# A change to a kernel

A Trainium2 kernel in Tile. Each change is traced through the code before it is run; then its result is given, and at the end why.

## The inputs

From the reference program:

~~~python
D_MODEL = 1024
BATCH = 1
SEQ = 512
DEPTH = 1
D_MIX = D_MODEL
HEAD_DIM = 64
D_ATTN = D_MIX // 2
N_HEADS = D_ATTN // HEAD_DIM
D_CONV = D_MIX - D_ATTN
D_IN = 3 * D_ATTN + 2 * D_CONV
CONV_WIDTH = 31
DILATED_BRANCHES = ((128, 1), (512, 4), (2048, 16))
ATTN_BLOCK = 128
N_GROUPS = 4
EXPERTS_PER_GROUP = 8
N_EXPERTS = N_GROUPS * EXPERTS_PER_GROUP
TOP_K_INNER = 2
D_EXPERT = D_MODEL // 2
MOE_BLOCK = 256
NORM_EPS = 1e-6
N_MOD = 6
CHUNK = 64
Q_BLOCK = 128
N_META = 16
SB_HEADS = 8
SB_HEAD_DIM = 64
GLA_HEADS = 4
GLA_HEAD_DK = 128
GLA_HEAD_DV = 256
GATE_RANK = 16
GATE_TAU = 16.0
D_FF = 2816
CONV_W = 3
N_BRANCHES = 2
EPS = 1e-6
SB_WIDTH = SB_HEADS * SB_HEAD_DIM
GLA_K_WIDTH = GLA_HEADS * GLA_HEAD_DK
GLA_V_WIDTH = GLA_HEADS * GLA_HEAD_DV
IN_WIDTHS = (SB_WIDTH, SB_WIDTH, SB_WIDTH, GLA_K_WIDTH, GLA_K_WIDTH, GLA_V_WIDTH, GLA_V_WIDTH, GATE_RANK, N_BRANCHES * D_MODEL)
_drawn_inputs = setup_inputs
def setup_inputs(seed=0):
    out = dict(first_inputs(seed))
    for name, value in second_inputs(seed + 1).items():
        if name != "x":
            out[name + "_2"] = value
    return out
def setup_inputs(seed=0):
    import zlib
    import numpy as np
    out = dict(_drawn_inputs(seed))
    spreads = {}
    factors = {'b_mod': 2.709,
     'g_norm1': 5.246,
     'conv_b': 8.0,
     'conv_ln_g': 7.401,
     'conv_ln_b': 7.242,
     'g_norm2': 3.135,
     'b_router_group': 8.0,
     'b_router_expert': 7.546,
     'gla_head_norm_2': 4.907,
     'norm_mix_post_2': 3.483,
     'norm_ffn_pre_2': 3.2,
     'conv_b_2': 5.098,
     'norm_ffn_post_2': 4.93}
    for name, (base, spread) in spreads.items():
        noise = np.random.default_rng([zlib.crc32(name.encode()), seed]).standard_normal(out[name].shape)
        drawn = base * np.exp(spread * noise) if base else spread * noise
        out[name] = __import__('jax').numpy.asarray(drawn.astype(out[name].dtype))
    for name, factor in factors.items():
        out[name] = (out[name] * factor).astype(out[name].dtype)
    return out
~~~

## The kernel

This version passes the check below. Parts that the changes do not touch are left out, as marked.

~~~python
import math
from contextlib import ExitStack
import numpy as np
import concourse.bass as bass
import concourse.tile as tile
import concourse.bacc as bacc
from concourse import mybir
from concourse.bass_utils import run_bass_kernel_spmd
F32 = mybir.dt.float32
F32R = mybir.dt.float32r
I32 = mybir.dt.int32
AF = mybir.ActivationFunctionType
OP = mybir.AluOpType
# ... lines 14 to 16 left out
P = 128
T = 512
D = 1024
KD = D // P
# ... lines 21 to 24 left out
NE = 32
DE = 512
COLS = [
    ("b_mod", 48), ("g_norm1", 8), ("w_router", 8 * 36), ("conv_b", 4), ("conv_ln_g", 4), ("conv_ln_b", 4),
    ("conv_w", 4 * 31), ("g_norm2", 8), ("c", 8),
    ("g_final", 8), ("norm_mix_pre", 8), ("b_gk", 4), ("gla_head_norm", 2),
# ... lines 31 to 37 left out
NCOL1 = COFF["g_final"][0]
# ... lines 39 to 41 left out
def pack_inputs(a):
    f = lambda n: np.asarray(a[n])
    parts = {
# ... lines 45 to 47 left out
        "g_norm2": col(f("g_norm2")), "g_final": col(f("g_final")),
# ... lines 49 to 68 left out
    R = lambda a0, n: range(a0, a0 + n * P, P)
# ... lines 70 to 128 left out
def block2_constants():
# ... lines 130 to 138 left out
    rst = np.ones((P, L), np.float32)
# ... lines 140 to 146 left out
    live = [[t, dt, g] for g, t, dt in gens]
# ... lines 148 to 161 left out
def build(nc, tc, I, out, dbg=None):
    with ExitStack() as ctx:
        _build(ctx, nc, tc, I, out, dbg or {})
def _build(ctx, nc, tc, I, out, dbg):
    mm = nc.tensor.matmul
# ... lines 167 to 174 left out
    def flat(t):
        return t.rearrange("p a b -> p (a b)")
# ... lines 177 to 179 left out
    const = ctx.enter_context(tc.tile_pool(name="const", bufs=1))
    X = ExitStack()
    xp = X.enter_context(tc.tile_pool(name="X", bufs=1, side="right"))
# ... lines 183 to 218 left out
                t = ring[0].tile([P, 2048], F32, name="raw", tag="raw", bufs=ring[1])
# ... lines 220 to 264 left out
        mm(ps, lh, rh, start=first, stop=False)
        mm(ps, lh, rl, start=False, stop=False)
        mm(ps, ll, rh, start=False, stop=last)
    H2 = ExitStack()
    h2p = H2.enter_context(tc.tile_pool(name="H2", bufs=1, side="right"))
    A = ExitStack()
    big = A.enter_context(tc.tile_pool(name="A", bufs=1, side="right"))
# ... lines 272 to 274 left out
    def cc(name, i=0, n=1):
        o = COFF[name][0] + i
        return cpk1[:, o:o + n] if o < NCOL1 else cpk2[:, o - NCOL1:o - NCOL1 + n]
    xt2 = [xp.tile([P, 4, L], F32, name=f"x{h}") for h in range(2)]
    hT = [t[:, i, :] for t in xt2 for i in range(4)]
    xT = [t[:, NM:] for t in hT]
    ident = const.tile([P, P], F32, name="ident")
    ones = const.tile([P, P], F32, name="ones")
    nc.vector.memset(ones, 1.0)
# ... lines 284 to 297 left out
    NOV = 2 * T // (CAP + 1)
    raw0 = ctx.enter_context(tc.tile_pool(name="raw0", bufs=2))
    raw1 = ctx.enter_context(tc.tile_pool(name="raw1", bufs=2))
# ... lines 301 to 312 left out
    castp = A.enter_context(tc.tile_pool(name="cast", bufs=1, side="right"))
    A1 = ExitStack()
    early = A1.enter_context(tc.tile_pool(name="A1", bufs=1))
    PA = ExitStack()
    pp = PA.enter_context(tc.tile_pool(name="psumA", bufs=1, space=PSUM))
# ... lines 318 to 322 left out
    for h in range(2):
        mm(pc[:, h, :], ones[0:1, :], c1[:, h * 512:(h + 1) * 512], start=True, stop=True)
    act(crow_h2, flat(pc), AF.Silu)
    ccol = early.tile([P, KD], F32, name="ccol")
    act(ccol, cc("c", 0, KD), AF.Silu)
    ccols = early.tile([P, KD, 32], F32, name="ccols")
    for k in range(KD):
        nc.gpsimd.tensor_scalar(ccols[:, k, :], ones[:, 0:32], ccol[:, k:k + 1], None, OP.mult)
# ... lines 331 to 384 left out
    for before, p in zip([None, *items], [*items, None]):
# ... lines 386 to 417 left out
    nc.gpsimd.tensor_tensor(gfp, cc("g_final", 0, 8), cc("norm_mix_pre", 0, 8), OP.mult)
# ... lines 419 to 423 left out
    def mod_gen():
        crow = crow_h2
        for n, (j, h) in enumerate(mod_order):
# ... lines 427 to 443 left out
            if n == 20:
                crow = flat(u)[:, :D]
# ... lines 446 to 448 left out
            tt(modc[:, c:c + 2], macc[:, c:c + 2], cc("b_mod", c, 2), OP.add)
# ... lines 450 to 452 left out
    def mod_columns():
        for ps, ev, c in rows_of:
# ... lines 455 to 458 left out
            tt(modc[:, c:c + 2], ps[:, 256:260:2], cc("b_mod", c, 2), OP.add)
# ... lines 460 to 462 left out
    for k in range(KD):
# ... lines 464 to 469 left out
        mm(pss[g, :], ones[:, 0:32], sq, start=(k < 4), stop=(k >= 4), skip_group_check=True)
    with tc.high_priority(offset=100):
        ev = big.tile([P, T], F32, name="ev", tag="sq", bufs=2)
        act(ev, pss, AF.Copy)
        mm(pst, ones, ev, start=True, stop=True)
# ... lines 475 to 484 left out
    def normed1(k0):
        next(mod)
        next(mod)
        stt(a1[:, k0:k0 + 2], modc[:, 8 + k0:10 + k0], 1.0, cc("g_norm1", k0, 2), OP.add, OP.mult)
# ... lines 489 to 540 left out
    def conv_gen():
        for m in range(4):
            for j in range(31 if m < 3 else 31 - NPT):
                src = u[:, m, 2 + j:2 + j + T]
                w = cc("conv_w", m * 31 + j)
                if j == 0:
                    ts(y[:, m, :], src, w, cc("conv_b", m), OP.mult, OP.add)
# ... lines 548 to 552 left out
        with tc.high_priority(offset=-300):
# ... lines 554 to 646 left out
    wr = lambda k: cc("w_router", 36 * k, 36)
# ... lines 648 to 651 left out
    nc.gpsimd.tensor_tensor(shr, cc("w_router", 0, KD * 36).rearrange("p (k n) -> p k n", n=36),
# ... lines 653 to 656 left out
    for k in range(KD):
        mm(ps[:, :36], ones, shr[:, k, :], start=(k == 0), stop=False)
    mm(ps[:, :36], ones[0:1, :], brow, start=False, stop=True)
    act(cbc, ps[:, :36], AF.Copy)
    A1.close()
    B = ExitStack()
    raw2 = B.enter_context(tc.tile_pool(name="raw2", bufs=6))
    ws.add_pool(raw2, 6, nmoe - 4)
    a2 = const.tile([P, KD], F32, name="a2")
    stt(a2, modc[:, 32:40], 1.0, cc("g_norm2", 0, 8), OP.add, OP.mult)
# ... lines 667 to 683 left out
    def router(st):
# ... lines 685 to 688 left out
        mm(plg[0][0:64, :], cc("w_router", 36 * m, 64), xs, start=(m == 0), stop=(m == KD - 1), skip_group_check=True)
        mm(plg[1][64:128, :], ones[:, 0:64], sq, start=(m == 0), stop=(m == KD - 1), skip_group_check=True)
# ... lines 691 to 707 left out
    def conv_norm():
        ps = p1("psl")
        for m in range(4):
            mm(ps, ones, y[:, m, :], start=(m == 0), stop=(m == 3))
        yield
        with tc.high_priority(offset=PCN):
# ... lines 714 to 717 left out
        with tc.high_priority(offset=PCN):
            tc.keep_in_program_order(nc.scalar.preload_act_table_set("natural_log_exp_and_others"))
            for m in range(4):
                sq = big.tile([P, T], F32, name="sqc", tag=("sq", "t512")[m % 2], bufs=2)
                act(sq, y[:, m, :], AF.Square)
                mm(ps2, ones, sq, start=(m == 0), stop=(m == 3))
# ... lines 724 to 728 left out
        with tc.high_priority(offset=PCN):
            for m in range(4):
                tt(y[:, m, :], y[:, m, :], r, OP.mult)
                act(y[:, m, :], y[:, m, :], AF.Silu, bias=cc("conv_ln_b", m), scale=cc("conv_ln_g", m))
# ... lines 733 to 735 left out
    def pe_taps():
        ps = p1("pyt")
        for i in range(NPT):
# ... lines 739 to 741 left out
            act(dg[:, i % 2, :], ident, AF.Copy, scale=cc("conv_w", 93 + j))
            mm(ps, dg[:, i % 2, :], u[:, 3, 2 + j:2 + j + T], start=(i == 0), stop=(i == NPT - 1))
        with tc.high_priority(offset=PCN):
            tt(y[:, 3, :], ps, y[:, 3, :], OP.add)
    cn = conv_norm()
    for m in range(6):
        if m == 3:
            pe_taps()
            nc.gpsimd.tensor_copy(flat(u)[:, :D], crow_h2)
# ... lines 751 to 758 left out
    for a in range(2):
        mt = big.tile([P, T], F32, name="mt", tag="t512", bufs=2)[:, :4 * NM].rearrange("p (k t) -> p k t", t=NM)
        act(mt, xt2[a][:, :, 0:NM], AF.Square)
        for k in range(4):
            mm(pm[:, :NM], ones, mt[:, k, :], start=(a == 0 and k == 0), stop=(a == 1 and k == 3))
    act(r1m, pm[:, :NM], AF.Sqrt, bias=epsb, scale=1.0 / D)
    nc.vector.reciprocal(r1m, r1m)
    for k in range(KD):
        nc.gpsimd.tensor_tensor(mnm[:, k, :], hT[k][:, 0:NM], r1m, OP.mult)
        nc.gpsimd.tensor_scalar(mnm[:, k, :], mnm[:, k, :], cc("norm_mix_pre", k), None, OP.mult)
# ... lines 769 to 787 left out
    with tc.high_priority(offset=50):
# ... lines 789 to 797 left out
    A.close()
    raw3 = B.enter_context(tc.tile_pool(name="raw3", bufs=5))
    ws.add_pool(raw3, 5, nmoe)
    M = ExitStack()
    mp = M.enter_context(tc.tile_pool(name="M", bufs=1, side="right"))
    ep = B.enter_context(tc.tile_pool(name="E", bufs=2))
    Q = ExitStack()
    rp = Q.enter_context(tc.tile_pool(name="R", bufs=1))
    lg = rp.tile([P, 4, 36], F32, name="lg")
    tt(lg, plg[:, :, 0:36], r4.to_broadcast([P, 4, 36]), OP.mult)
    PA.close()
    PB = ExitStack()
    pp = PB.enter_context(tc.tile_pool(name="psumB", bufs=1, space=PSUM))
# ... lines 811 to 813 left out
    FB = NPR + 2
    NB = FB + NOV
    sid = mp.tile([P, 2, 4], F32, name="sid")
    tsl = mp.tile([P, NB], F32, name="tsl")
    wsl = mp.tile([P, NB], F32, name="wsl")
# ... lines 819 to 821 left out
    h2h = wide(mp, "h2h", "h2h", F32R)[1]
    h2h = [h2h[:, i] for i in range(4)]
    hs2 = [[ep.tile([P, D], F32, name="h2s", tag="x", bufs=3)] for _ in range(3)]
    hs2.append([ep.tile([P, DE], F32, name="h2s", tag=t, bufs=1) for t in ("hs", "hT")])
    for i in range(4):
        act(h2h[i], h2[i], AF.Copy, scale=r4[:, i])
# ... lines 828 to 841 left out
    def scratch(tag, n, *shape):
        t = (rp if n < DE else ep).tile([P, n], F32, name=tag, tag=tag, bufs=1)[:, :math.prod(shape)]
        names = "abcd"[:len(shape)]
        return t.rearrange(f"p ({' '.join(names)}) -> p {' '.join(names)}", **dict(zip(names[1:], shape[1:])))
# ... lines 846 to 860 left out
    eg, es = scratch("s1", 256, 4, 4, 8), sm(4, 8)
# ... lines 862 to 875 left out
    trr = ep.tile([P, 4, 256], F32R, name="trr", tag="oh", bufs=1)
    trlr, onesr = trr[:, 0, 0:P], trr[:, 0, P:2 * P]
    nc.gpsimd.tensor_copy(trlr, trl)
    nc.gpsimd.tensor_copy(onesr, ones)
    psk = pms("psk")
    mm(psk[:, :P], trlr, flat(ohs), start=True, stop=False)
    for i in range(3):
        mm(psk[:, (i + 1) * NE:P], onesr, ohs[:, i:i + 1, :].to_broadcast([P, 3 - i, NE]), start=False, stop=(i == 2))
    rk = psk[:, :P].rearrange("p (i e) -> p i e", e=NE)
    low_rows(0)
    by_tile = lambda v: v[:, None, :].to_broadcast([P, 4, NE])
    def slots_to(dst, q):
        t = scratch("s1", 256, 2, 4, NE)
        tt(t, oh, q[:, None].to_broadcast([P, 2, 4, NE]), OP.mult)
        nc.vector.reduce_sum(dst, t, axis=AX.X)
    q = sm(4, NE)
    ts(q, rk, CAP - 0.5, 8.0 * T, OP.is_ge, OP.mult)
    tt(q, q, by_tile(e64), OP.add)
    tt(q, q, rk, OP.add)
    slots_to(sid0, q)
    def slots():
        tc.keep_in_program_order(nc.vector.reduce_sum(tot, ohs.bitcast(F32).rearrange("p i e -> p e i"), axis=AX.X))
        cn = pms("pcn")[:, :NE]
        mm(cn, ones, tot, start=True, stop=True)
        key, hot, c1, c2, pos, cap, base, t, d, nb, g = [sm(NE) for _ in range(11)]
        def best(oh, k):
            mx = sm(1)
            red(mx, k, axis=AX.X, op=OP.max)
            ts(oh, k, mx, None, OP.is_equal)
        def trade(oh, place):
            at, to = sm(1), sm(1)
            tt(t, oh, pos, OP.mult)
            nc.vector.reduce_sum(at, t, axis=AX.X)
            ts(at, at, float(place), None, OP.subtract)
            ts(to, at, -1.0, None, OP.mult)
            ts(t, pos, float(place), None, OP.is_equal)
            stt(pos, t, at, pos, OP.mult, OP.add)
            stt(pos, oh, to, pos, OP.mult, OP.add)
        stt(key, cn, float(NE), cand, OP.mult, OP.add)
        best(hot, key)
        stt(key, cn, -float(NE), cand, OP.mult, OP.add)
        stt(key, hot, -1.0e5, key, OP.mult, OP.add)
        best(c1, key)
        stt(key, c1, -1.0e5, key, OP.mult, OP.add)
        best(c2, key)
        copy(pos, iota[:, :NE])
        for oh_, place in ((hot, 2 * NPR), (c1, NE - 2), (c2, NE - 1)):
            trade(oh_, place)
        ts(cap, hot, float(CAP), float(CAP), OP.mult, OP.add)
        tt(t, c1, c2, OP.add)
        stt(cap, t, -float(CAP // 2), cap, OP.mult, OP.add)
        ts(t, pos, 2 * NPR + 0.5, float(CAP), OP.is_ge, OP.mult)
        stt(base, pos, float(CAP), t, OP.mult, OP.add)
        ts(t, pos, NE - 1.5, -float(CAP // 2), OP.is_ge, OP.mult)
        tt(base, base, t, OP.add)
        tt(d, cn, cap, OP.subtract)
        nbc = scratch("hs", DE, NE, 4)
        tt(nbc, bc(d, 4), thr[:, None, :].to_broadcast([P, NE, 4]), OP.is_ge)
        nc.vector.reduce_sum(nb, nbc, axis=AX.X)
        nc.vector.tensor_tensor_scan(cs, ones[:, :NE], nb, 0.0, OP.mult, OP.add)
        tt(g, cs, nb, OP.subtract)
        ts(g, g, 128.0, float(FB * P), OP.mult, OP.add)
        tt(g, g, cap, OP.subtract)
        tt(g, g, base, OP.subtract)
        tt(q, rk, by_tile(cap), OP.is_ge)
        tt(q, q, by_tile(g), OP.mult)
        tt(q, q, by_tile(base), OP.add)
        tt(q, q, rk, OP.add)
        slots_to(sid, q)
        eo = sm(NOV + 1 + NE)
        for n, tag in enumerate(("hs", "hT")):
            at = scratch(tag, DE, NE // 2, NE)
            tt(at, iota[:, n * NE // 2:][:, :NE // 2, None].to_broadcast([P, NE // 2, NE]),
               pos[:, None, :].to_broadcast([P, NE // 2, NE]), OP.is_equal)
            tt(at, at, io(NE, NE // 2), OP.mult)
            nc.vector.reduce_sum(eo[:, NOV + 1 + n * NE // 2:][:, :NE // 2], at, axis=AX.X)
        cmp_ = scratch("hs", DE, NOV, NE)
        tt(cmp_, iota[:, 0:NOV][:, :, None].to_broadcast([P, NOV, NE]),
           cs[:, None, :].to_broadcast([P, NOV, NE]), OP.is_ge)
        nc.vector.reduce_sum(eo[:, 0:NOV], cmp_, axis=AX.X)
        ts(eo[:, 0:NOV], eo[:, 0:NOV], float(NE - 1), None, OP.min)
        copy(eo[:, NOV:NOV + 1], cs[:, NE - 1:NE])
        copy(ovf, eo)
# ... lines 959 to 965 stand in the diff
        act(ge, gd, AF.Exp)
        nc.vector.reduce_sum(pg, ge, axis=AX.X)
        nc.vector.reciprocal(pg, pg)
        tc.keep_in_program_order(tt(ex, v2, v1, OP.subtract))
        act(ex, ex, AF.Exp)
        ts(den, ex, 1.0, None, OP.add)
        nc.vector.reciprocal(den, den)
        tt(wk[0], den, pg, OP.mult)
        tt(wk[1], wk[0], ex, OP.mult)
        pstab = pms("pstab")
        for k in range(2):
            blk, pos, c = sm(4), sm(4), scratch("s1", 256, 4, NB - 1)
            tc.keep_in_program_order(stt(c, io(NB - 1), 128.0, bc(sid[:, k, :], NB - 1), OP.mult, OP.subtract))
            ts(c, c, -127.5, None, OP.is_le)
            nc.vector.reduce_sum(blk, c, axis=AX.X)
            stt(pos, blk, -128.0, sid[:, k, :], OP.mult, OP.add)
            vv = scratch(("hs", "hT")[k], DE, 4, 3, NB)
            tt(vv[:, :, 0, :], io(NB), bc(blk, NB), OP.is_equal)
            tt(vv[:, :, 1, :], vv[:, :, 0, :], bc(tok, NB), OP.mult)
            tt(vv[:, :, 2, :], vv[:, :, 0, :], bc(wk[k], NB), OP.mult)
            for i in range(4):
                po = rp.tile([P, P], F32, name="po", tag="po", bufs=3)
                ts(po, iota[:, :P], pos[:, i:i + 1], None, OP.is_equal)
                mm(pstab[:, :3 * NB], po, flat(vv[:, i]), start=(k == 0 and i == 0), stop=(k == 1 and i == 3))
        t = sm(NB)
        ts(t, pstab[:, :NB], 1000.0, -1000.0, OP.mult, OP.add)
        tt(tsl, pstab[:, NB:2 * NB], t, OP.add)
        copy(wsl, pstab[:, 2 * NB:3 * NB])
    fixed = [False]
    def fix(i):
        return tc.keep_in_program_order(i) if fixed[0] else i
    def gather(base, n, sid, banks=()):
        x = [ep.tile([P, KD, P], F32, name="x", tag="x", bufs=3) for _ in range(n)]
        return x, gather_steps(base, x, sid, list(banks))
    def slots_of(base, x, sid):
        n = len(x) * P
        oh = ep.tile([P, 4, 256], F32R, name="oh", tag="oh", bufs=1)
        if base == 0.0:
            sp = sid
        else:
            sp = ep.tile([P, 2, 4], F32, name="sp", tag="sp")
            tc.keep_in_program_order(ts(sp, sid, base, None, OP.subtract))
        for i in range(4):
            ts(oh[:, i, :n], iota[:, :n], sp[:, 0, i:i + 1], None, OP.is_equal)
            stt(oh[:, i, :n], iota[:, :n], sp[:, 1, i:i + 1], oh[:, i, :n].bitcast(F32), OP.is_equal, OP.add)
            if i % 2:
                yield oh
    def rows_out(x):
        def out(k, ps):
            for b in range(len(x)):
                act(x[b][:, k, :], ps[:, b * P:(b + 1) * P], AF.Identity, bias=sh2(k))
                ts(x[b][:, k + 1, :], ps[:, 256 + b * P:][:, :P], sh2(k + 1), None, OP.add)
        return out
    def row_products(ps, oh, n, k, parts, tiles=range(4)):
        for i in tiles:
            for w in parts:
                fix(mm(ps[k // 2][:, k % 2 * 256:][:, :n], w[i][:, k * P:(k + 1) * P], oh[:, i, :n],
                       start=(i == 0 and w is h2h and k % 2 == 0), stop=(i == 3 and w is h2l and k % 2 == 1),
                       skip_group_check=True))
    def gather_steps(base, x, sid, banks):
        n, out = len(x) * P, rows_out(x)
        for oh in slots_of(base, x, sid):
            yield
        def products(k, parts, tiles=range(4)):
            row_products(ps, oh, n, k, parts, tiles)
        late, ps = None, {}
        done = len(banks)
        if done:
            ps = {k: b("psg") for k, b in enumerate(banks)}
            for i in range(4):
                for k in range(KD):
                    products(k, [h2h], [i])
        for k in range(KD):
            if k // 2 not in ps:
                ps[k // 2] = pms("psg")
            products(k, [h2l] if done else [h2h, h2l])
            if late is not None and k % 2 == 0:
                out(late, ps[late // 2])
            late = k - 1
            yield
        out(late, ps[late // 2])
        yield
    def run(g):
        for _ in g:
            pass
    def both(ps, l, w, i, first, last):
        for b in range(2):
            s = slice(CAP * b, CAP * b + CAP)
            fix(mm(ps[s, :], l[:, s], w[:, 2 * b + i, :], start=first, stop=last, skip_group_check=True))
    def three(ps, l, ws3, i, first, last):
        for g in range(4):
            s = slice(32 * g, 32 * g + 32)
            fix(mm(ps[s, :], l[:, s], ws3[max(g - 1, 0)][:, i, :], start=first, stop=last, skip_group_check=True))
    def gate_up(x, ps, p=None):
        one = p == HOT
        for k in range(KD):
            if p == TRI:
                if k % 4 == 0:
                    w = ws.several(3, 512)
                three(ps, x[:, k, :], w, k % 4, k == 0, k == KD - 1)
                yield
                continue
            if k % (4 if one else 2) == 0:
                w = ws.nxt(512)
            if one:
                fix(mm(ps, x[:, k, :], w[:, k % 4, :], start=(k == 0), stop=(k == KD - 1)))
            else:
                both(ps, x[:, k, :], w, k % 2, k == 0, k == KD - 1)
            yield
    def hidden_T(hs):
        pt = pms("pht")
        for k in range(4):
            fix(transpose(pt[:, k * P:(k + 1) * P], hs[:, k * P:(k + 1) * P], ident))
        return pt
    def hidden(pt, t=None):
        if t is None:
            t = ep.tile([P, 4, P], F32, name="hT", tag="hT", bufs=1)
        act(flat(t), pt, AF.Copy)
        return t
    def down(t, psd, p=None):
        one = p == HOT
        for k in range(4):
# ... lines 1088 to 1094 left out
            if k % 2 == 0 or not one:
                w = ws.nxt(512)
            for n in range(2):
                if one:
                    fix(mm(psd[n], t[:, k, :], w[:, k % 2 * 2 + n, :], start=(k == 0), stop=(k == 3)))
                else:
                    both(psd[n], t[:, k, :], w, n, k == 0, k == 3)
                yield
    def weighted(psd, w, spare=False):
        yh, yl = [(ep.tile([P, D], F32R, name="yx", tag="x", bufs=3) if spare else
                   yp.tile([P, D], F32R, name=n, tag=n)) for n in ("yh", "yl")]
        for n in range(2):
            s = slice(n * 512, (n + 1) * 512)
            act(yh[:, s], psd[n], AF.Copy, scale=w)
            stt(yl[:, s], psd[n], w, yh[:, s].bitcast(F32), OP.mult, OP.subtract)
        return yh, yl
    def slots_T(t, spare=False):
        o = ep.tile([P, T], F32R, name="ohT", tag="hT", bufs=1) if spare else yp.tile([P, T], F32R, name="ohT", tag="ohT")
        tc.keep_in_program_order(ts(o, iota, t, None, OP.is_equal))
        return o
    class RowSums:
        def __init__(self, ps):
            self.pss, self.bank, self.pend = ps("pss"), ps, []
        def ready(self, m):
            if m % 2 == 0:
                if m:
                    self.add()
                self.sq = ep.tile([P, KD, P], F32, name="sq", tag="x", bufs=3).rearrange("p (a k) n -> p a (k n)", a=2)
            act(self.sq[:, m % 2, :], xT[m], AF.Square)
            self.pend.append((m, self.sq[:, m % 2, :]))
        def add(self):
            for m, sq in self.pend:
                for n, w in enumerate((ones[:, 0:32], g2r[:, m, :])):
                    g = m % 2 * 2 + n
                    mm(self.pss[32 * g:32 * g + 32, :], w, sq, start=(m < 2), stop=(m >= 6), skip_group_check=True)
            self.pend = []
        def done(self):
            ev = ep.tile([P, DE], F32, name="ev", tag="hs", bufs=1)
            act(ev, self.pss, AF.Copy)
            s12 = self.bank("ps12")[:, :8].rearrange("p (i n) -> p i n", n=2)
            for i in range(4):
                mm(s12[:, i, :], ev[:, i * P:(i + 1) * P], sel, start=True, stop=True)
            r0, r1, r2 = [rs_[:, n, 1:5] for n in range(3)]
            act(r0, s12[:, :, 0], AF.Sqrt, bias=epsb, scale=1.0 / D)
            nc.vector.reciprocal(r0, r0)
            tt(r1, r0, r0, OP.mult)
            tt(r1, r1, s12[:, :, 1], OP.mult)
            act(r1, r1, AF.Sqrt, bias=epsb, scale=1.0 / D)
            nc.vector.reciprocal(r1, r1)
            tt(r2, r0, r1, OP.mult)
    def scatter(rows, o, bank, ready=lambda m: None):
        yh, yl = rows
        def add(m, ps):
            stt(xT[m], ps, gt2(m), xT[m], OP.mult, OP.add)
            ready(m)
        late = None
        for m in range(KD):
            ps = bank("psx")
            s = slice(m * P, (m + 1) * P)
            fix(mm(ps, yh[:, s], o, start=True, stop=False))
            fix(mm(ps, yl[:, s], o, start=False, stop=True))
            if late:
                add(*late)
            late = m, ps
            yield
        add(*late)
    side, xs = [], {}
    hs = {}
    nothing = lambda: (None for _ in range(8))
    def advance():
        for g in list(side):
            if next(g, g) is g:
                side.remove(g)
    def start_gather(p, sid, banks=()):
        n = 2
        x, g = gather(float(p * P), n, sid, banks)
        xs.update({p + i: x[i] for i in range(n)})
        side.append(g)
    start_gather(0, sid0, (pms, pms, pms, pdn))
    for n in range(7):
# ... lines 1175 to 1186 stand in the diff
        xs.update({p + i: x[i] for i in range(n)})
        *_, oh = slots_of(float(p * P), x, sid)
        yield
        out = rows_out(x)
        for k0 in (0, 4):
            ps = {k // 2: pms("psg") for k in (k0, k0 + 2)}
            for k in range(k0, k0 + 4):
                row_products(ps, oh, n * P, k, [h2h, h2l])
            for k in (k0, k0 + 2):
                out(k, ps[k // 2])
            yield
    def steps(g, n):
        for _ in range(n):
            next(g)
            advance()
    def close_item(q):
        tt(hs[q], hs[q], pu[q], OP.mult)
# ... lines 1204 to 1209 stand in the diff
        if q is not None:
            close_item(q)
        if nx not in xs:
            rest = pick(nx - nx % 2)
            next(rest)
        pg[p] = pgu("pgu")
        g = gate_up(xs[p], pg[p], p)
        steps(g, 4)
        if q is not None:
            pt = hidden_T(hs.pop(q))
            t = hidden(pt)
        if rest:
            next(rest)
        steps(g, 4)
        hs[p] = ep.tile([P, DE], F32, name="hs", tag="hs", bufs=1)
        act(hs[p], pg[p], AF.Silu)
        late = nothing()
        if q is not None:
            psd = [pdn("pdn"), pdn("pdn")]
            steps(down(t, psd, q), 8)
            o = slots_T(tsl[:, q:q + 1])
            late = scatter(weighted(psd, wsl[:, q:q + 1]), o, pms)
        if rest:
            next(rest)
        pu[p] = pgu("pgu")
        g = gate_up(xs[p], pu[p], p)
        for _ in range(2):
            steps(g, 4)
            for _ in range(4):
                next(late)
        run(late)
    q = items[-1]
    close_item(q)
    t = hidden(hidden_T(hs.pop(q)))
    fixed[0] = False
    psd = [pdn("pdn"), pdn("pdn")]
    o_last = slots_T(tsl[:, q:q + 1])
    run(down(t, psd))
    last = weighted(psd, wsl[:, q:q + 1])
    n_over = nc.values_load(ovf[0:1, NOV:NOV + 1], min_val=0, max_val=NOV)
    main = ws
    with tc.For_i(0, n_over, 1) as o:
        cols = ep.tile([P, 3], F32, name="cols")
        copy(cols[:, 0:1], ovb[:, bass.ds(o, 1)])
        copy(cols[:, 1:2], tsl[:, bass.ds(o + FB, 1)])
        copy(cols[:, 2:3], wsl[:, bass.ds(o + FB, 1)])
        e = nc.sync.value_load(ovf[0:1, bass.ds(o, 1)], min_val=0, max_val=NE - 1)
        ws = Stream([(I["w_moe"][bass.ds(e, 1), i, :, :].rearrange("a p n -> (a p) n"), (2048,), False)
                     for i in range(6)])
        ws.add_pool(raw2, 6)
        (x,), g = gather(cols[:, 0:1], 1, sid)
        run(g)
        pgo = [pgu("pg"), pgu("pu")]
        for h in range(2):
            run(gate_up(x, pgo[h], HOT))
        ho = ep.tile([P, DE], F32, name="hs", tag="hs", bufs=1)
        act(ho, pgo[0], AF.Silu)
        tt(ho, ho, pgo[1], OP.mult)
        t = hidden(hidden_T(ho), ep.tile([P, KD, P], F32, name="x", tag="x", bufs=3)[:, :4])
        pdo = [pdn("pdn"), pdn("pdn")]
        run(down(t, pdo, HOT))
        run(scatter(weighted(pdo, cols[:, 2:3], True), slots_T(cols[:, 1:2], True), pms))
    ws = main
    PB.close()
    PB = ExitStack()
    pp = PB.enter_context(tc.tile_pool(name="psumB2", bufs=1, space=PSUM))
    pns, psx, pdn, pvv = pb("ns", 1), pb("sx", 2), pb("dn", 2), pb("vv", 3)
    tc.keep_in_program_order(nc.scalar.preload_act_table_set("sqrt_and_others"))
    class Halves:
        def tile(self, shape, dt, name, tag, bufs):
            if tag == "whi":
                self.t = raw1.tile([P, 2048], dt, name="wsplit", tag="raw", bufs=2)
            return self.t[:, :1024] if tag == "whi" else self.t[:, 1024:]
    ws.pool, ws.rc, ws.rings, ws.lo = Halves(), 2, ws.rings[:1], tt
    ws.rings[0][3], ws.pin = len(plan), nmoe + 1
    ws.hold_at(nmoe + 2)
    ws.load()
    ws.cast(ws.i + 2)
    uh = wide(mp, "uh", "h2h", F32R)[0]
    ult, _ = halves("ul", F32R)
# ... lines 1290 to 1295 left out
    shift = ep.tile([P, DE], F32, name="shift", tag="hT", bufs=1)[:, :256]
# ... lines 1297 to 1306 left out
        raw = []
# ... lines 1308 to 1335 left out
    def spread(r, bank):
        dg = flat(ep.tile([P, KD, P], F32, name="dg", tag="x", bufs=3))[:, :T]
# ... lines 1338 to 1340 left out
        mm(ps, ones, dg, start=True, stop=True)
# ... lines 1342 to 1369 left out
    B.close()
    HP = ctx.enter_context(tc.tile_pool(name="H", bufs=1))
# ... lines 1372 to 1381 left out
    def psum_pool(name, n1, n2):
        st = ExitStack()
        pool = st.enter_context(tc.tile_pool(name=name, bufs=1, space=PSUM))
# ... lines 1385 to 1413 left out
    E = ((O5, NM + T // 2), (NM + T // 2, L))
    def part(ap, a):
        return ap[:, E[a][0]:E[a][1]]
    class Sums:
# ... lines 1418 to 1422 left out
        def flush(self, a, last=True):
            for sq in self.pend[a]:
                mm(self.ps[a], ones, part(sq, a), start=(self.n[a] == 0), stop=last)
# ... lines 1426 to 1443 left out
    for k in range(KD):
        stt(xT[k], xT[k], cc("g_final", k), rsf, OP.mult, OP.mult)
    dr = ctx.enter_context(tc.tile_pool(name="dram", bufs=1, space=DRAM))
# ... lines 1447 to 1449 left out
    M.close()
    H2.close()
    X.close()
    C = ExitStack()
    cp = C.enter_context(tc.tile_pool(name="C", bufs=1, side="right"))
# ... lines 1455 to 1482 left out
    sp_ = SB.enter_context(tc.tile_pool(name="SB", bufs=1, side="right"))
# ... lines 1484 to 1501 left out
    PB.close()
# ... lines 1503 to 1509 left out
    def decay(m):
        t, g = t5("ga"), t5("gg")
        for a in range(2):
# ... lines 1513 to 1515 left out
            act(t[:, s], ps, AF.Abs, bias=cc("b_gk", m))
            ts(g[:, s], ps, cc("b_gk", m), 0.0, OP.add, OP.min)
# ... lines 1518 to 1641 left out
    def sb_meta():
# ... lines 1643 to 1665 left out
        po = p1("psm")
        for h in range(8):
            b, hp = h % 2, h // 2
            mm(po[64 * b:64 * b + 64, hp * NM:(hp + 1) * NM], sv[:NM, 0, h * 64:(h + 1) * 64],
               z[:, (4 * b + hp) * NM:(4 * b + hp + 1) * NM], start=True, stop=True)
        copy(sbT[:, :, 0:NM], po[:, :4 * NM].rearrange("p (a t) -> p a t", t=NM))
# ... lines 1672 to 1708 left out
        slot = (7 * g + li) % 4
# ... lines 1710 to 1734 left out
    PS.close()
# ... lines 1736 to 1739 left out
    SB.close()
    GT = ExitStack()
    gp = GT.enter_context(tc.tile_pool(name="GT", bufs=1, side="right"))
# ... lines 1743 to 1763 left out
    def rec_gen():
        for c in range(5):
            n = P if c < 4 else NM
            if c < 4:
# ... lines 1768 to 1771 left out
                act(flat(kt), pt, AF.Copy)
# ... lines 1773 to 1775 left out
            for g in range(2):
                ps = p1("po")
# ... lines 1778 to 1809 left out
    GT.close()
    C.close()
    C = ExitStack()
    cp = C.enter_context(tc.tile_pool(name="C2", bufs=1, side="right"))
    PS.close()
# ... lines 1815 to 1825 left out
    ts(hn, cc("gla_head_norm", 0, 2), 1.0 / 32, None, OP.mult)
    oh, ol = rows(s8b("oha"), s8b("ohb")), rows(s8b("ola"), s8b("olb"))
    pn, pss = p2("pn"), []
    for d in range(2):
# ... lines 1830 to 1835 left out
        for a in range(2):
            for h in range(4):
                mm(pn[32 * h:32 * h + 32, a, :H5], ones[:, 0:32], ends(sqs[h])[:, a], start=(d == 0), stop=(d == 1),
# ... lines 1839 to 1847 left out
    for g in range(2):
        pss.append(gate_mm())
        for h in (2 * g, 2 * g + 1):
            pr = p2("pr")
            q = slice(32 * h, 32 * h + 32)
            for a in range(2):
                mm(pr[:, a, :H5], ones[q, :], ends(rh)[q, a], start=True, stop=True)
# ... lines 1855 to 1878 left out
    hT = rows(*hTt)
    mx = rows(s8("mxa"), s8("mxb"))
    PS.close()
# ... lines 1882 to 1894 left out
    def mix_out(m, a):
        ps = pso.pop((m, a))
        act(part(mx[m], a), ps, AF.Copy, scale=cc("norm_mix_post", m))
# ... lines 1898 to 1915 left out
        with tc.high_priority(offset=100):
            su.rstd(a, r, D)
    C.close()
    C = ExitStack()
    cp = C.enter_context(tc.tile_pool(name="C3", bufs=1, side="right"))
    nh = rows(s8("nha", F32R), s8("nhb", F32R))
    nl = rows(s8("nla", F32R), s8("nlb", F32R))
    def h_gen(a):
        for k in range(KD):
            with tc.high_priority(offset=200):
                t, h, g = cp.tile([P, T], F32, name="t", tag="y", bufs=3)[:, :E[a][1] - E[a][0]], part(hT[k], a), cc("norm_ffn_pre", k)
# ... lines 1927 to 1975 left out
    def ffn_tile(m, ps, pg):
# ... lines 1977 to 1982 left out
        act(y2, u[:, :, 0:256], AF.Identity, bias=cc("conv_b2", m), scale=cc("conv_w2", 3 * m))
        for j in (1, 2):
            stt(y2, u[:, :, j:j + 256], cc("conv_w2", 3 * m + j), y2, OP.mult, OP.add)
# ... lines 1986 to 1993 left out
    def flat_rows(*tiles):
        return [flat(t)[:, i * D:(i + 1) * D] for t in tiles for i in range(2)]
    h1t = [flat(s8("h1t"))[:, :2 * D].rearrange("p (i d) -> p i d", d=D) for _ in range(2)]
# ... lines 1997 to 2000 left out
    def residual_T(k):
        pt = p1("pt")
        for i in range(4):
            transpose(pt[:, i * P:(i + 1) * P], hT[k][:, NM + i * P:NM + (i + 1) * P], ident)
# ... lines 2005 to 2053 left out
    for half in range(2):
        for m in range(11 * half, 11 * half + 11):
            pss = ffn_mm(m)
            if m == 0:
                for a in range(2):
                    su.rstd(a, r2, D)
                for k in range(KD):
                    dump(f"h1_{k}", hT[k])
# ... lines 2062 to 2067 left out
    PS.close()
    C.close()
# ... lines 2070 to 2072 left out
    I = {k: nc.dram_tensor(k, v.shape, mybir.dt.from_np(v.dtype), kind="ExternalInput").ap()
         for k, v in arrays.items()}
# ... lines 2075 to 2079 left out
~~~

## The check

Each version is built for the chip and then run in the instruction-level simulator with its race detector on. The run must end, and the outputs must be finite and agree with the reference within bounds. A version can fail by a data race, a semaphore race, a deadlock, NaN or inf, wrong values, a read of memory that it has not written, or a refusal by the build. The simulator fills memory that was never written with NaN and refuses most reads of bytes that still belong to an earlier tile. Tile gives a tile its slot at its first write; tiles of one tag take their slots in the order in which the code first writes them, while other ready work may be reordered; a deadlock over slots is found when the kernel is built.

## Change 1, to the kernel above

~~~diff
--- before.py
+++ after.py
@@ -959,7 +959,6 @@
         tc.keep_in_program_order(ts(ovb, iota[:, :NOV], 128.0, float(FB * P), OP.mult, OP.add))
     cs = sm(NE)
     def route_rest():
-        slots()
         gd, ge, pg, ex, den = sm(4, 4), sm(4, 4), sm(4), sm(4), sm(4)
         wk = [sm(4), sm(4)]
         tc.keep_in_program_order(tt(gd, lg[:, :, 0:4], bc(gmx, 4), OP.subtract))
@@ -1175,12 +1174,8 @@
         advance()
         if n == 1:
             low_rows(1, 2, 3)
-    route_rest()
+    slots()
     g2r = mp.tile([P, KD, 32], F32, name="g2r")
-    for k in range(KD):
-        nc.gpsimd.tensor_scalar(g2r[:, k, :], ones[:, 0:32], cc("g_final", k), cc("g_final", k), OP.mult, OP.mult)
-    Q.close()
-    yp = B.enter_context(tc.tile_pool(name="Y", bufs=1))
     def pick(p):
         n = 2
         x = [ep.tile([P, KD, P], F32, name="x", tag="x", bufs=3) for _ in range(n)]
@@ -1204,6 +1199,12 @@
     pg, pu = {}, {}
     for at in range(len(items)):
         p, q = items[at], items[at - 1] if at else None
+        if at == 1:
+            route_rest()
+            for k in range(KD):
+                nc.gpsimd.tensor_scalar(g2r[:, k, :], ones[:, 0:32], cc("g_final", k), cc("g_final", k), OP.mult, OP.mult)
+            Q.close()
+            yp = B.enter_context(tc.tile_pool(name="Y", bufs=1))
         nx = items[at + 1] if at + 1 < len(items) else p
         fixed[0] = at > 0
         rest = None
~~~

### Trace

1. The hunks in order.
- Hunk 1 removes `slots()` from the head of `route_rest`. It touches what `slots` writes, among it `sid`, `cs`, `ovf`, `ovb`, scratch tags "s1" (pool `rp`), "hs" and "hT" (pool `ep`, bufs=1), and PSUM `pcn` from `pms`.
- Hunk 2 calls `slots()` where `route_rest()` stood. It removes the `g2r` fill, `Q.close()` and the opening of pool "Y" from before the loop. The `g2r` allocation stays.
- Hunk 3 puts `route_rest()`, the eight GpSimd writes of `g2r`, `Q.close()` and the opening of `yp` at the top of trip `at == 1`, ahead of `fixed[0] = at > 0` and `close_item(q)`. It touches tags "hs", "hT", "s1" and "po", PSUM `pstab`, and `tsl`, `wsl`.

2. Does `slots()` still run at a valid point? It was the first statement of `route_rest`, and it now runs at the same program position. Its results `sid`, `cs`, `ovf` and `ovb` are written before any `pick`, as before. `route_rest` reads `sid[:, k, :]`, `lg`, `gmx`, `v1`, `v2` and `tok`. The `rp` tiles among these stay valid because `Q.close()` follows `route_rest()` in hunk 3. Nothing is lost here.

3. Does trip 0 need anything that is now delayed? With `at = 0`, `q` is None, so `close_item`, `hidden_T`, `down`, `slots_T` and `weighted` are skipped and `late = nothing()`.
- `tsl` and `wsl` are first read in `slots_T(tsl[:, q:q + 1])` and `weighted(psd, wsl[:, q:q + 1])`, at trip 1, after `route_rest()`.
- `yp` is looked up by those closures only at trip 1, after its assignment.
- `g2r` is read in `RowSums.add`, which the printed loop does not use: `scatter(..., o, pms)` takes the default `ready`.

No read moves ahead of its writer.

4. Trip 0 by hand, tag "hs".
- `pg[p] = pgu("pgu")`, then eight steps of `gate_up`.
- `hs[p] = ep.tile([P, DE], F32, name="hs", tag="hs", bufs=1)`, then `act(hs[p], pg[p], AF.Silu)`. This write takes the only slot of tag "hs" in `ep`. Call the tile H0.
- `pu[p] = pgu("pgu")` and eight more steps follow.

The trip ends with H0 written but not yet read. Its remaining accessors all lie in trip 1: `tt(hs[q], hs[q], pu[q], OP.mult)` in `close_item`, and the four `transpose(pt[...], hs[:, k * P:(k + 1) * P], ident)` in `hidden_T(hs.pop(q))`. The slot is released only after these five complete.

5. Trip 1, `route_rest`, k = 0. The line is `vv = scratch(("hs", "hT")[k], DE, 4, 3, NB)`. In `scratch`, `(rp if n < DE else ep)` with n = DE = 512 chooses `ep`, with `tag="hs"` and `bufs=1`. So `vv` (call it V0) competes for the slot that H0 holds. The code order of first writes on the tag is H0, V0, then H1 (`hs[p]` of trip 1). The first write `tt(vv[:, :, 0, :], io(NB), bc(blk, NB), OP.is_equal)` must wait for H0's release. H0's release needs instructions written later in the program. In the passing version V0 was written and consumed before the loop, so H0 simply followed it. The question is whether H0's readers can run ahead of V0's write.

6. Data dependencies alone. `close_item` needs H0 and `pu[items[0]]`, both finished in trip 0. The transposes need `close_item`, `ident` and a PSUM tile `pht`. None of them reads a result of `route_rest`. Tile may reorder other ready work, so `close_item` can pass the blocked V0 write on the same engine, unless an ordering edge or a slot ties it back. Steps 7 and 8 test those two.

7. The `pms` slots. `pstab = pms("pstab")` in `route_rest` and `pt = pms("pht")` in `hidden_T` come from the same factory. The definition of `pms` (lines 811 to 813) is left out. The printed analogue `pb("ns", 1), pb("sx", 2), ...` and the use `(pms, pms, pms, pdn)` show one ring per factory, with the argument naming the tile. On one tag, first writes follow code order.
- First write of `pstab`: `mm(pstab[:, :3 * NB], po, flat(vv[:, i]), start=(k == 0 and i == 0), ...)` at k = 0, i = 0. It reads V0.
- First write of `pht`: the k = 0 transpose in `hidden_T`, later in the code, so it comes after the first write of `pstab`. If `pick` runs in this trip, its `psg` tiles are allocated at `next(rest)` after `hidden_T` and do not alter this order.

The chain is therefore:
- V0's first write waits for H0's release.
- H0's release waits for the transposes into `pht`.
- The first transpose waits for the first write of `pstab`, by tag order.
- The first write of `pstab` waits for V0.

This cycle does not depend on the number of banks in the ring, because it comes from the order of first writes and not from a shortage of slots.

8. Ordering edges. `route_rest()` runs while `fixed[0]` is still False from trip 0, and its matmuls are not wrapped in `fix`. The transposes of trip 1 are wrapped, as `fix(transpose(...))` with `fixed[0]` True. The exact reach of `keep_in_program_order` is not stated, and the Trainium skill does not say. Such an edge can only add constraints to the TensorE stream. It cannot remove the tie of step 7.

9. Tag "hT", k = 1. The earlier holders are the `h2s` tile in `hs2` and the `at` scratch of `slots`, both consumed before the loop. Trip 0 allocates no "hT" tile, since `hidden` is skipped. V1 takes the slot, and `hidden(pt)` follows once the four k = 1 matmuls have read it. Taken alone this tag closes, though the stop matmul of `pstab` is stuck behind V0.

10. Pools and space. `rp` now stays open through trip 0, and "Y" opens after `Q.close()` as before. `ep`'s tags "x", "oh", "sp", "hs", "hT" and "cols" are the same set as in the passing version. No pool opens between the old and new positions of `Q.close()`, so the stacking order R then Y is kept and the peak does not visibly grow.

11. Operands. The moved `nc.gpsimd.tensor_scalar` writes SBUF `g2r` from SBUF `ones` and `cc("g_final", k)`, with no PSUM operand. It is unchanged and legal. Whether `cpk2` is loaded by then rests on left-out lines, and a later position only helps. The `pstab` accumulation group has its own tile, with `start` on its first matmul.

12. Weighing. Steps 2, 3 and 9 to 11 close. Steps 4 to 7 give a cycle among slots: the single "hs" slot held by H0, the scratch V0 that needs it, and `pstab` ahead of `pht` in the `pms` order. It holds on every schedule and is found at build time, before any simulation could show a race or wrong values. The remaining doubt is the unprinted definition of `pms`. The forecast is a deadlock over slots when the kernel is built.

Verdict before the run: it deadlocks (chance of passing: 8 in 100).

### Result

The version deadlocked.

~~~text
DeadlockException: Deadlock detected!
Tile uh_5838 (needed by I-5841, InstActivation from kernel.py::1292) is waiting for a slot of tag 'h2h' of pool 'M' (bufs=1); all of that tag's slots are held by h2h_2202.
Tile raw_2707 (needed by I-2708, InstDMACopy from kernel.py::225) is waiting for a slot of tag 'raw' (without tag= or offset=, a tile's tag is its name) of pool 'raw3' (bufs=5); all of that tag's slots are held by raw_2171, raw_2173, raw_2175, raw_2177, raw_2179.
Tile hs_2568 (needed by I-2569, InstTensorTensor from kernel.py::982) is waiting for a slot of tag 'hs' (without tag= or offset=, a tile's tag is its name) of pool 'E' (bufs=1); all of that tag's slots are held by hs_2496.
Tile po_2581 (needed by I-2582, InstTensorScalarPtr from kernel.py::987) is waiting for a slot of tag 'po' (without tag= or offset=, a tile's tag is its name) of pool 'R' (bufs=3); all of that tag's slots are held by po_2572, po_2575, po_2578.
Tile raw_2645 (needed by I-2646, InstDMACopy from kernel.py::223) is waiting for a slot of tag 'raw' (without tag= or offset=, a tile's tag is its name) of pool 'raw2' (bufs=6); all of that tag's slots are held by raw_2062, raw_2068, raw_2470, raw_2529, raw_2536, raw_2638.
If the tiles on a line above must be live at the same time, raise bufs= for their tag or give some of them another tag.
  line 2077, in kernel: with tile.TileContext(nc) as tc:
~~~

## Trying a fix

Steps 4 to 7 found it. hs_2568 is the k = 0 `vv`, held off by hs_2496, trip 0's `hs[p]`. Likely po_2581 queues behind the three `po` tiles read with it. The deferred `route_rest()` exposes this; `vv` needs a slot with no live holder: "hT".

~~~diff
--- before.py
+++ after.py
@@ -979,5 +979,5 @@
             nc.vector.reduce_sum(blk, c, axis=AX.X)
             stt(pos, blk, -128.0, sid[:, k, :], OP.mult, OP.add)
-            vv = scratch(("hs", "hT")[k], DE, 4, 3, NB)
+            vv = scratch("hT", DE, 4, 3, NB)
             tt(vv[:, :, 0, :], io(NB), bc(blk, NB), OP.is_equal)
             tt(vv[:, :, 1, :], vv[:, :, 0, :], bc(tok, NB), OP.mult)
~~~

Trip 0 writes no "hT" tile, so both `vv` tiles pass through that slot in turn, before `hidden(pt)` needs it. The k = 0 matmuls release it for k = 1, and `pstab` precedes `pht` harmlessly. Shape and tag size are unchanged, so no space is added. The remaining risk is a second fault behind the first, in the left-out `pms` ring, the item order or the activation tables; passing is likelier. Chance of passing: 85 in 100.

The patched version passed the check.

The run confirms that moving the k = 0 `vv` to "hT" opens the cycle and that no second fault stood behind it; the patched version was not run on a chip. The patch cures the fault and keeps the deferred `route_rest()`. It gives up the overlap of the two `vv` tiles: the second waits for the first one's four matmuls. The `pms` ring rested on left-out lines. No other printed place needs the same mend.

## Why change 1 failed

A tag whose slots are all held cannot serve a further tile while the last readers of every holder wait, directly or through another tag, on that further tile. Here the tag has one slot: trip 0's `hs[p]` holds it, and the k = 0 `vv` waits for it. The rule comes from the order of first writes within a tag and from the message. The tie back through `pms` stays likely, since its definition is left out. In the original kernel `route_rest()` ran before the loop, so `vv` was released before `hs[p]` was written.

On a chip. The build stops while the instructions are being ordered, so no program exists and nothing reaches a chip.

The trace in hindsight. Steps 4 and 5 decided it and hold. The message confirms `vv` by its line, 982; it gives the holder only as hs_2496, which the code order of the tag makes trip 0's `hs[p]`. Step 7, the link from `pht` back to `pstab`, rested on the left-out definition of `pms`. The deadlock shows that some link closes the cycle, but it lists no PSUM tag, so that link stays likely. Step 9 found that tag "hT" closes when taken alone, and the patched version, which sends both `vv` tiles through it, agrees. Step 8 left the reach of `keep_in_program_order` open, and the runs do not settle it. Steps 10 and 11 rested partly on left-out lines; the pass of the patched version shows no fault there. The trace did not foresee the 'po' stall, a consequence of the blocked `vv`.

To carry over. When a block is moved into a software-pipelined loop, list each tag its scratch tiles borrow and check whether tiles from the previous trip still hold all of that tag's slots, with readers written later in the code. A tag with bufs=1 needs only one such tile. Then check whether those readers are ordered behind the moved block, for example through a shared PSUM tag.
